# A change to a kernel

A Trainium2 kernel in raw Bass. Each change is traced through the code before it is run; then its result is given, and at the end why.

## The inputs

From the reference program:

~~~python
D_MODEL = 2048
BATCH = 1
SEQ = 512
DEPTH = 1
DEC_BATCH = 8
DEC_SEQ = 4
PAST_LEN = 4096
PAGE_SIZE = 128
D_MIX = D_MODEL
D_POOL = D_MIX // 2
POOL_WINDOWS = (2, 4, 8, 16)
POOL_GROUP = D_POOL // len(POOL_WINDOWS)
MAX_WIN = max(POOL_WINDOWS)
POOL_STATE = MAX_WIN - 1
D_SGU = D_MIX - D_POOL
SGU_HEADS = 8
SGU_HEAD_DIM = D_SGU // SGU_HEADS
CHUNK = 128
D_IN = D_POOL + 2 * D_SGU
MEM_LEN = 256
MEM_HEADS = 4
MEM_HEAD_DIM = D_MODEL // MEM_HEADS
PEER_HEADS = 8
PEER_N_KEYS = 128
PEER_N_EXPERTS = PEER_N_KEYS * PEER_N_KEYS
PEER_QUERY_DIM = 256
PEER_HALF = PEER_QUERY_DIM // 2
PEER_TOPK = 16
PEER_BLOCK = 128
ALPHA = (2.0 * DEPTH) ** 0.25
BETA = (8.0 * DEPTH) ** -0.25
LN_EPS = 1e-5
kernel_name = "hybrid_pool_sgu_peer_mem_decode_step"
_drawn_inputs = setup_inputs
def setup_inputs(seed: int = 0) -> dict:
    key = jax.random.key(seed)
    ks = jax.random.split(key, 32)
    def nrm(k, shape, scale=1.0):
        return jax.random.normal(k, shape, dtype=jnp.float32) * scale
    L, D = DEPTH, D_MODEL
    return {
        'x_prompt': nrm(ks[0], (BATCH, SEQ, D)),
        'x_sample': nrm(ks[1], (DEC_BATCH, DEC_SEQ, D)),
        'mem_prompt': nrm(ks[2], (BATCH, MEM_LEN, D)),
        'cache_pool': nrm(ks[3], (L, DEC_BATCH, POOL_STATE, D_POOL)),
        'cache_mem_k': nrm(ks[4], (L, DEC_BATCH, MEM_LEN, MEM_HEADS, MEM_HEAD_DIM)),
        'cache_mem_v': nrm(ks[5], (L, DEC_BATCH, MEM_LEN, MEM_HEADS, MEM_HEAD_DIM), BETA),
        'w_in': nrm(ks[6], (L, D, D_IN), D ** -0.5),
        'pool_w': nrm(ks[7], (L, len(POOL_WINDOWS), POOL_GROUP, POOL_GROUP), POOL_GROUP ** -0.5),
        'pool_scale': 1.0 + nrm(ks[8], (L, D_POOL), 0.02),
        'sgu_ln_g': 1.0 + nrm(ks[9], (L, D_SGU), 0.02),
        'sgu_ln_b': nrm(ks[10], (L, D_SGU), 0.02),
        'sgu_w': nrm(ks[11], (L, SGU_HEADS, CHUNK, CHUNK), CHUNK ** -0.5),
        'sgu_b': 1.0 + nrm(ks[12], (L, SGU_HEADS, CHUNK), 0.02),
        'w_out': nrm(ks[13], (L, D_MIX, D), BETA * D_MIX ** -0.5),
        'ln1_g': 1.0 + nrm(ks[14], (L, D), 0.02),
        'ln1_b': nrm(ks[15], (L, D), 0.02),
        'w_mq': nrm(ks[16], (L, D, D), D ** -0.5),
        'w_mk': nrm(ks[17], (L, D, D), D ** -0.5),
        'w_mv': nrm(ks[18], (L, D, D), BETA * D ** -0.5),
        'w_mo': nrm(ks[19], (L, D, D), BETA * D ** -0.5),
        'ln2_g': 1.0 + nrm(ks[20], (L, D), 0.02),
        'ln2_b': nrm(ks[21], (L, D), 0.02),
        'peer_wq': nrm(ks[22], (L, D, PEER_HEADS * PEER_QUERY_DIM), D ** -0.5),
        'peer_subkeys': nrm(ks[23], (L, 2, PEER_N_KEYS, PEER_HALF), PEER_HALF ** -0.5),
        'peer_u': nrm(ks[24], (L, PEER_N_EXPERTS, D), D ** -0.5),
        'peer_v': nrm(ks[25], (L, PEER_N_EXPERTS, D), BETA),
        'ln3_g': 1.0 + nrm(ks[26], (L, D), 0.02),
        'ln3_b': nrm(ks[27], (L, D), 0.02),
    }
def setup_inputs(seed=0):
    import zlib
    import numpy as np
    out = dict(_drawn_inputs(seed))
    spreads = {}
    factors = {'sgu_ln_g': 7.86,
     'sgu_ln_b': 8.426,
     'sgu_b': 2.792,
     'ln3_g': 24.166,
     'ln3_b': 23.602,
     'pool_scale': 3.002}
    for name, (base, spread) in spreads.items():
        noise = np.random.default_rng([zlib.crc32(name.encode()), seed]).standard_normal(out[name].shape)
        drawn = base * np.exp(spread * noise) if base else spread * noise
        out[name] = __import__('jax').numpy.asarray(drawn.astype(out[name].dtype))
    for name, factor in factors.items():
        out[name] = (out[name] * factor).astype(out[name].dtype)
    return out
~~~

## The kernel

This version passes the check below. Parts that the changes do not touch are left out, as marked.

~~~python
from contextlib import ExitStack
import concourse.bass as bass
from concourse import mybir
ALU = mybir.AluOpType
ACT = mybir.ActivationFunctionType
AX = mybir.AxisListType
F32 = mybir.dt.float32
FR = mybir.dt.float32r
U32 = mybir.dt.uint32
P = 128
D = 2048
KC = D // P
# ... lines 13 to 16 left out
T = SEQ + NS
# ... lines 18 to 22 left out
SH = 8
MEM = 256
MT = MEM // P
# ... lines 26 to 45 left out
MK0, MV0, V0, U0, A0, WO0, MQ0, MO0, WQ0, NPANEL = 0, 16, 32, 40, 48, 56, 72, 88, 104, 120
BASE = 16512
XB = KC * T * 4
H_HI, H_LO, Y_HI, Y_LO = (BASE + n * XB for n in range(4))
RAW = BASE + 4 * XB
W_HI = RAW + 2 * D * 4
W_LO = W_HI + 2 * D * 4
# ... lines 53 to 55 left out
def program(nc, a, o):
    ctx = ExitStack()
    with ctx:
# ... lines 59 to 71 left out
        raw = at("raw", RAW, [P, 2, KC, P])
        w_hi = at("w_hi", W_HI, [P, 2, KC, P], FR)
        w_lo = at("w_lo", W_LO, [P, 2, KC, P], FR)
# ... lines 75 to 100 left out
        streams = [(MK0, row_blocks(a["w_mk"][0]), 0, 16), (MV0, row_blocks(a["w_mv"][0]), 0, 16),
                   (V0, w_in, 16, 8), (U0, w_in, 8, 8), (A0, w_in, 0, 8),
                   (WO0, panels(a["w_out"][0]), 0, 16), (MQ0, panels(a["w_mq"][0]), 0, 16),
                   (MO0, panels(a["w_mo"][0]), 0, 16), (WQ0, panels(a["peer_wq"][0]), 0, 16)]
        raw_in = [sem("raw_in0"), sem("raw_in1")]
        hi_ready = sem("hi_ready")
        lo_ready = sem("lo_ready")
        panel_done = sem("panel_done")
# ... lines 109 to 141 left out
        def pe_panel(pe, u, x_hi, x_lo, first=False, n=T, middle=None):
            s = u[1]
            pe.wait_ge(lo_ready, u[0] + 1)
# ... lines 145 to 147 left out
            for k in range(KC):
                if middle is not None and k == KC // 2:
                    middle()
                for w, x in ((w_hi, x_hi), (w_hi, x_lo), (w_lo, x_hi)):
                    for b, t0, t1 in parts:
                        last = nc.tensor.matmul(pp[s][:, b, 0:t1 - t0], w[:, s, k, :], x[:, k, t0:t1],
                                                start=(k == 0 and w is w_hi and x is x_hi),
                                                stop=(k == KC - 1 and w is w_lo))
            last.then_inc(panel_done, 1)
        def act_split(act, u, first=False):
            s = u[1]
            act.wait_ge(raw_in[s], u[2])
            if not first:
                act.wait_ge(panel_done, u[0] - 1)
            nc.scalar.activation(w_hi[:, s], raw[:, s], ACT.Copy).then_inc(hi_ready, 1)
        def act_split_ahead(act, u):
            s = u % 2
            act.wait_ge(raw_in[s], num(u)[2])
            act.wait_ge(panel_done, u - 2 - s)
            nc.scalar.activation(wx_hi[s][:, :, :], raw[:, s], ACT.Copy).then_inc(hi_ready, 1)
        def dve_split_ahead(dve, u):
            s = u % 2
            dve.wait_ge(hi_ready, u + 1)
            nc.vector.tensor_tensor(wx_lo[s][:, :, :], raw[:, s], wx_hi[s][:, :, :].bitcast(F32),
                                    ALU.subtract).then_inc(lo_ready, 1)
        def dve_split(dve, u):
            s = u[1]
            dve.wait_ge(hi_ready, u[0] + 1)
            nc.vector.tensor_tensor(w_lo[:, s], raw[:, s], w_hi[:, s].bitcast(F32),
                                    ALU.subtract).then_inc(lo_ready, 1)
        def num(u):
            return (u, u % 2, 16 * (u // 2 + 1))
# ... lines 180 to 182 left out
        def pairs(eng, u0, n, body, skip_first=0, skip_last=0, issued=0):
            for c in range(issued, skip_first):
                body(num(u0 + c), c)
            if n - skip_first - skip_last >= 2:
                assert skip_first % 2 == 0
                with eng.Fori(skip_first // 2, (n - skip_last) // 2) as i:
                    for d in range(2):
                        body(in_loop(u0, i, d), i * 2 + d)
            for c in range(n - skip_last, n):
                body(num(u0 + c), c)
# ... lines 193 to 219 left out
        def dve_norm(dve, nm, buf, lo_out=None, hi=None, after=None):
            nm.wait(dve, "mu_out", 1)
            for c in range(nm.n):
                nc.vector.tensor_tensor(buf[:, c, :], buf[:, c, :], flat(mu[:, :, :]), ALU.subtract).then_inc(nsem["xc"], 1)
# ... lines 224 to 226 left out
        def dve_apply(dve, nm, buf, lo_out=None, hi=None, after=None, less=False):
            nm.wait(dve, "std", 1)
            nc.vector.reciprocal(rs[:, :, :], rs[:, :, :])
            dve.drain()
            for c in range(nm.n + 2):
                if c < nm.n:
                    if c >= 2:
                        nm.wait(dve, "ya", c - 1)
                    if less:
                        nc.vector.tensor_tensor(buf[:, c, :], buf[:, c, :], flat(mu[:, :, :]), ALU.subtract)
                        dve.drain()
                    nc.vector.tensor_tensor(yt[:, c % 2, :], buf[:, c, :], flat(rs[:, :, :]), ALU.mult)\
                        .then_inc(nsem["yt"], 1)
                if lo_out is not None and c >= 2:
                    k = c - 2
                    nm.wait(dve, "hi", k + 1)
                    nc.vector.tensor_tensor(lo_out[:, k, :], ya[:, k % nm.slots, :], hi[:, k, :].bitcast(F32),
                                            ALU.subtract).then_inc(nsem["used"], 1)
# ... lines 245 to 255 left out
        def act_summed(act, u0, nm, split):
# ... lines 257 to 265 left out
            pairs(act, u0, KC, body, skip_first=4)
# ... lines 267 to 273 left out
        def dve_less_shift(nm, c, buf=r):
            nc.vector.tensor_tensor(buf[:, c, :], buf[:, c, :], flat(mu[:, :, :]), ALU.subtract).then_inc(nsem["xc"], 1)
        def dve_variance(dve, nm):
# ... lines 277 to 279 left out
            dve.drain()
            for b in range(2):
                last = nc.vector.scalar_tensor_tensor(rs[:, b, :], pt[b][:, 0:HT], EPS, rs[:, b, :], ALU.add, ALU.subtract)
# ... lines 283 to 287 left out
        row_tiles = [(a["mem_prompt"][0, t * P:(t + 1) * P, :], P, mem_hi, mem_lo, t * P) for t in range(MT)] + \
# ... lines 289 to 291 left out
        def row_views(m, part):
            _, rn, hi, lo, t0 = row_tiles[m // NG]
# ... lines 294 to 301 left out
        st = at("st", Y_HI + SH * T * 4, [P, SH, T])
# ... lines 303 to 433 left out
        xr = at("xr", H_HI, [P, KC, T])[:, :, 0:S]
        xs_r = at("xs_r", H_LO, [P, KC, T])[:, :, 0:S]
        ident_r = at("ident_r", CST + 1024, [P, P], FR)
        eix = at("eix", TMP + 20288, [P, P], U32)
        gw0 = at("gw0", TMP + 20800, [P, P])
        eixs = at("eixs", TMP + 21312, [P, NS], U32)
        gws = at("gws", TMP + 21440, [P, NS])
        s_s = at("s_s", TMP + 21568, [P, NS])
        wrs = at("wrs", TMP + 21696, [P, NS])
        alpha_s = at("alpha_s", TMP + 21824, [P, 8])
        rst = at("rst", TMP + 21856, [P, 5, 8])
        est = at("est", CST + 512, [NS, P], U32)
        gst = at("gst", CST + 1024, [NS, P])
        s_0 = at("s_0", CST + 512, [P, P])
        wr0 = at("wr0", CST + 1024, [P, P])
        gbuf = [at(f"gbuf{n}", Y_HI + 8192 * n, [P, D]) for n in range(NG_BUF)]
        row_g, row_b = gbuf[0], gbuf[1]
        fold = [None, gbuf[2], gbuf[3], gbuf[4]]
        y_row = [gbuf[2], gbuf[3], gbuf[4]]
        junk = gbuf[5]
        xr_done, xr_out = sem("xr_done"), sem("xr_out")
        smp_in = sem("smp_in")
        gath_in = [sem(f"gath_in{n}") for n in range(NG_BUF)]
        step_done, s_ge = sem("step_done"), sem("s_ge")
        tail_in, folded, rt_done, row_ready = sem("tail_in"), sem("folded"), sem("rt_done"), sem("row_ready")
        ln_act, ln_dve, out_done = sem("ln_act"), sem("ln_dve"), sem("out_done")
        ACT_LN = {x: n + 1 for n, x in enumerate("sum0 sq0 std0 sum1 sq1 std1 sum2 sum3 sq2 std2 sum4 sq3 std3 sq4 std4".split())}
        DVE_LN = {x: n + 1 for n, x in enumerate("mean0 var0 mean1 var1 mean2 mean3 var2 mean4 var3 var4".split())}
        U_S, U_0, V_S, V_0 = 0, NS, NS + P, 2 * NS + P
        NSTEP = 2 * (NS + P)
        def gate_columns(eng, column):
            for ht in range(2 * ND):
                i0 = PICK // 2 + 2 * ht
                if ht == 0:
                    for i in range(2):
                        for d in range(2):
                            column(i0 + i, d, (ht, i, d))
                else:
                    with eng.Fori(0, 2) as i:
                        for d in range(2):
                            column(i + i0, d, (ht, i, d))
        def group(gate, g):
            ht, i, d = gate
            return i * 8 + (16 * ht + 4 * d + g), i * 32 + (16 * d + 4 * g)
        @block.sync
        def _(sp):
            def rows_load(n):
                src, rn = row_tiles[n][:2]
                if n >= 3 and row_slot[n] < 3:
                    sp.wait_ge(tr_done, NG * (n - 2 if n < 6 else 3))
                sp.dma_start(rows[0:rn, row_slot[n], :], src).then_inc(row_in[row_slot[n]], 16)
            def panel_load(view, c0):
                def load(u, c):
                    if not isinstance(u[0], int) or u[0] >= 2:
                        sp.wait_ge(lo_ready, u[0] - 1)
                    sp.dma_start(raw[:, u[1]], view[:, :, c + c0, :]).then_inc(raw_in[u[1]], 16)
                return load
            panel_load(streams[0][1], 0)(num(0), 0)
            for n in range(2):
                rows_load(n)
            panel_load(streams[0][1], 0)(num(1), 1)
            for u0, view, c0, n in streams:
                load = panel_load(view, c0)
                if u0 == MK0:
                    for c in range(2, 6):
                        load(num(u0 + c), c)
                    for m in range(2, len(row_tiles) - 1):
                        rows_load(m)
                    pairs(sp, u0, n, load, skip_first=6, issued=6)
                elif u0 == V0:
                    for c in range(2):
                        load(num(u0 + c), c)
                    rows_load(len(row_tiles) - 1)
                    pairs(sp, u0, n, load, skip_first=2, issued=2)
                elif u0 == MO0:
                    sp.wait_ge(panel_done, MQ0 + 3)
                    for b in range(DB):
                        if b >= 2:
                            sp.wait_ge(kr_tr, AH * (b - 1))
                        sp.dma_start(kv[:, b % 2], a["cache_mem_k"][0, b].rearrange("(t p) h d -> p t (h d)", p=P))\
                            .then_inc(kv_in[b % 2], 16)
                        if b == 2:
                            sp.wait_ge(kt_stored, 16)
                            sp.wait_ge(nat_stored[1], 16)
                            for x in range(2):
                                sp.dma_start(ktp[x][:, :, :], k_scr[8 * x:8 * x + 8].rearrange("c p m -> p c m")).then_inc(kvp_in, 16)
                    for b in range(DB):
                        if b < 2:
                            sp.wait_ge(kr_tr, AH * (DB - 1 + b))
                        for m in range(MT):
                            if b >= 2:
                                sp.wait_ge(sv_done, MT * (b - 2) + m + 1)
                            sp.dma_start(kv[:, b % 2, m, :],
                                         a["cache_mem_v"][0, b, m * P:(m + 1) * P].rearrange("p h d -> p (h d)"))\
                                .then_inc(v_in[b % 2][m], 16)
                        if b == 1:
                            sp.wait_ge(ks_done, DB * AH)
                            sp.wait_ge(kvp_in, 32)
                            for x in range(2):
                                sp.dma_start(vp[x][:, :], o["v"][0, 0, x * P:(x + 1) * P].rearrange("p h d -> p (h d)"))\
                                    .then_inc(kvp_in, 16)
                    sp.wait_ge(sv_done, MT * DB)
                    for c in range(2):
                        load(num(u0 + c), c)
                    pairs(sp, u0, n, load, skip_first=2, issued=2)
                else:
                    pairs(sp, u0, n, load)
            uv = a["peer_ut"]
            vv = a["peer_v"][0].rearrange("(b p) (s d) -> s b p d", p=P, s=2)
            gv = g_scr.rearrange("h p (q i) t -> q p h i t", i=4)
            def u_load(i, d, h, free=None):
                if free is not None:
                    sp.wait_ge(t_lo, free)
                sp.dma_start(u_raw[:, d, h * HD:(h + 1) * HD], uv[i * 2 + d][:, h * HD:(h + 1) * HD])\
                    .then_inc(u_in[d][h], 16)
            def next_u(i, d, h):
                u_load(i + 1, d, h, i * 4 + (2 * d + h + 1))
            def s_store(i, d):
                sp.wait_ge(ge_done, i * 2 + (d + 1))
                sp.dma_start(s_scr[i * 2 + d], fg[:, d, :]).then_inc(f_stored[d], 16)
            def p_store(b):
                sp.wait_ge(gm_done, gated_count(b))
                sp.dma_start(p_scr[b // 4][:, b % 4, :], fs[:, b % 4, :]).then_inc(f_stored[b % 4], 16)
            def fours_part(x, q, k, n):
                for dst, i in ((g4, q),) + (((a4, k),) if k is not None else ()):
                    sp.dma_start(dst[x][:, 2 * n:2 * n + 2, :, :], gv[i][:, 2 * n:2 * n + 2]).then_inc(g4_in[x], 16)
            def v_load(s, b, d, free=None):
                if free is not None:
                    sp.wait_ge(lo_done, free)
                sp.dma_start(v_raw[:, d, :], vv[s, b]).then_inc(val_in[d], 16)
            def p_load(k, x, free=None):
                if free is not None:
                    sp.wait_ge(lo_done, free)
                sp.dma_start(p_f[x][:, :, :], p_scr[k]).then_inc(p_in[x], 16)
            for d in range(2):
                sp.wait_ge(lo_ready, NPANEL - 1 + d)
# ... lines 570 to 672 left out
        def _(pe):
            mm, turn = nc.tensor.matmul, nc.tensor.transpose
            pe.wait_ge(ident_ready, 3)
            def row_turns(n):
                pe.wait_ge(row_in[row_slot[n]], 16 * row_use[n])
                rn = row_tiles[n][1]
# ... lines 679 to 689 left out
            def memory_rows(st, k):
                u = 16 * st + k
                pe.wait_ge(lo_ready, u + 1)
                for bank in range(8):
                    m, g = bank // 4, bank % 4
                    if st == 1 and k == 0:
                        pe.wait_ge(evacuated, 2 * (bank + 1))
                    for x, w in ((mem_hi, w_hi), (mem_hi, w_lo), (mem_lo, w_hi)):
                        last = mm(kv_bank[bank], x[:, k, m * P:(m + 1) * P],
                                  w[:, u % 2, 4 * g:4 * g + 4, :].rearrange("p c n -> p (c n)"),
                                  start=(k == 0 and x is mem_hi and w is w_hi), stop=(k == KC - 1 and x is mem_lo))
                last.then_inc(panel_done, 1)
# ... lines 702 to 704 left out
            for st in range(2):
                for k in range(KC):
                    memory_rows(st, k)
            for n in range(MT, len(row_tiles)):
                row_turns(n)
            pe.wait_ge(evacuated, V0)
            for g in range(8):
                if g < 4:
                    pe.wait_ge(tr_free, NG * len(row_tiles) - 3 + g)
# ... lines 714 to 749 left out
            def behind_norm(u0, nm):
                pe.wait_ge(evacuated, u0)
                for k in range(KC):
                    nm.wait(pe, "used", k + 1)
                    for s in range(3):
                        if k == 0:
                            pe.wait_ge(lo_ready, u0 + s + 1)
                        hi, lo = ((w_hi[:, s, k, :], w_lo[:, s, k, :]) if s < 2 else (wx_hi[0][:, k, :], wx_lo[0][:, k, :]))
# ... lines 758 to 764 left out
                        if k == KC - 1:
                            last.then_inc(panel_done, 1)
            def fourth_panel(u0, ks):
                pe.wait_ge(lo_ready, u0 + 4)
# ... lines 769 to 773 left out
                if ks[-1] == KC - 1:
                    last.then_inc(panel_done, 1)
# ... lines 776 to 799 left out
            summed(V0, 8, h_hi, h_lo, vt, sgu_norm)
# ... lines 801 to 820 left out
            pairs(pe, U0, 8, lambda u, c: pe_panel(pe, u, h_hi, h_lo))
# ... lines 822 to 850 left out
            def out_part(s, ks, first=False, last=False):
                for k in ks:
                    for w, x in ((w_hi, y_hi), (w_hi, y_lo), (w_lo, y_hi)):
                        for b in range(2):
                            one = mm(pp[s][:, b, 0:HT], w[:, s, k, :], x[:, k, b * HT:(b + 1) * HT],
                                     start=(first and k == ks[0] and w is w_hi and x is y_hi),
                                     stop=(last and k == ks[-1] and w is w_lo))
                if last:
                    one.then_inc(panel_done, 1)
            pe.wait_ge(ysp_lo, SH)
            pe.wait_ge(lo_ready, WO0 + 1)
            pe.wait_ge(pp_lo, 4)
            out_part(0, list(range(8, 16)) + list(range(4)), first=True)
            pe.wait_ge(lo_ready, WO0 + 2)
# ... lines 865 to 875 left out
            pairs(pe, MQ0, 16, lambda u, c: pe_panel(pe, u, h_hi, h_lo), skip_first=4, issued=4)
# ... lines 877 to 1055 left out
                last.then_inc(ijt_done, 1)
            gate_columns(pe, column)
            with pe.Fori(PICK // 2 + 4 * ND, NK // 2) as i:
                for d in range(2):
                    column(i, d)
            pe.wait_ge(g_out, 16 * 2 * ND)
            def values(s, i, d):
                m = i * 4 + (s * NK + d)
                b = i * 4 + d if isinstance(i, int) else None
                pe.wait_ge(lo_done, i * 8 + 2 * (s * NK + d + 1))
                for c in range(8):
                    if b == 0 and s == 1:
                        pe.wait_ge(acc_done, c + 1)
                    elif b == 0 and c == 4:
                        pe.wait_ge(sc_out, 2 * PH)
                    elif b == 0 and c == 6:
                        pe.wait_ge(ge_done, NK)
                    for w, x in ((v_hi, p_hi), (v_hi, p_lo), (v_lo, p_hi)):
                        last = mm(acc_bank(c), w[:, d, c * P:(c + 1) * P], x[:, d, :],
                                  start=(b == 0 and w is v_hi and x is p_hi), stop=(b == NK - 1 and w is v_lo))
                    if b == NK - 1:
                        last.then_inc(vd_done, 1)
                if b != NK - 1:
                    last.then_inc(vm_done, 1)
            for s in range(2):
                for d in range(4):
                    values(s, 0, d)
                with pe.Fori(1, NK // 4 - 1) as i:
                    for d in range(4):
                        values(s, i, d)
                for d in range(4):
                    values(s, NK // 4 - 1, d)
            pe.wait_ge(acc_done, KC)
            for t in range(ND):
                banks = [pl[:, 0], pl[:, 1], pt[0], pt[1]] if t == 1 else [turn_bank(g) for g in range(4)]
                if t == 2:
                    pe.wait_ge(ln_act, ACT_LN["sum2"])
                for c in range(KC):
                    last = turn(banks[c // 4][:, c % 4 * P:(c % 4 + 1) * P], r[:, c, S + t * P:S + (t + 1) * P], ident[:, :])
                last.then_inc(rt_done, 1)
        @block.scalar
        def _(act):
            f = nc.scalar.activation
            def next_split(u):
                if isinstance(u[0], int):
                    act_split(act, num(u[0] + 1), first=u[0] + 1 < 2)
                else:
                    v = u[0] + 1
                    act_split(act, (v, 1 - u[1], u[2] + 16 * u[1]))
            def panel(use, split=True):
                def body(u, c):
                    if split:
                        next_split(u)
                    act.wait_ge(panel_done, u[0] + 1)
                    use(u, c)
                return body
            def rows_out(n):
                for m in range(n * NG, (n + 1) * NG):
                    act.wait_ge(tr_done, m + 1)
                    ps, hi = row_views(m, 0)
                    f(hi, ps, ACT.Copy).then_inc(tr_hi, 1)
            act_split(act, num(0), first=True)
# ... lines 1118 to 1124 stand in the diff
                        c0 = bank % 4 * 512 + half * MEM
                        f(kv_nat[st][:, bank // 4, c0:c0 + MEM], kv_bank[bank][:, half * MEM:(half + 1) * MEM], ACT.Copy)\
                            .then_inc(evacuated, 1)
            for n in range(MT, len(row_tiles)):
                rows_out(n)
            for g in range(8):
                act.wait_ge(kvt_done, g + 1)
                f(k_t[:, 2 * g:2 * g + 2, :], kv_bank[g % 4].rearrange("p (c m) -> p c m", c=2), ACT.Copy).then_inc(kvn_ready, 1)
            def vt_use(u, c):
                f(vt[:, c, :].rearrange("p (b t) -> p b t", b=2), pp[u[1]][:, :, 0:HT],
                  ACT.Gelu_apprx_tanh).then_inc(evacuated, 1)
            act.wait_ge(nat_stored[1], 16)
            pairs(act, V0, 8, panel(vt_use))
            act.wait_ge(nat_stored[0], 16)
            act.wait_ge(kt_stored, 16)
            act.wait_ge(const_in, 16 * 7)
            act_norm(act, sgu_norm, sln_g, sln_b, vt)
            def u_use(u, c):
                if not isinstance(u[0], int) or c >= 2:
                    act.wait_ge(y_ready, c - 1)
                f(ug[:, u[1], :].rearrange("p (b t) -> p b t", b=2), pp[u[1]][:, :, 0:HT],
                  ACT.Gelu_apprx_tanh).then_inc(evacuated, 1)
                act.wait_ge(y_ready, c + 1)
                f(y_hi[:, c + SH, :], yf[:, u[1], :], ACT.Copy).then_inc(ysp_hi, 1)
            act.wait_ge(st_ready, SH)
            pairs(act, U0, 8, panel(u_use), skip_first=2)
            def mixed_out(g):
                act.wait_ge(pm_done, g + 1)
                for c in range(2):
                    f(yp[:, c, 0:SEQ], pl[:, c, :], ACT.Copy, scale=pscale[:, 2 * g + c:2 * g + c + 1])
                    f(yp[:, c, SEQ:T], pt[0][:, c * NS:(c + 1) * NS], ACT.Copy,
                      scale=pscale[:, 2 * g + c:2 * g + c + 1]).then_inc(yp_ready, 1)
                for c in range(2):
                    act.wait_ge(yp_ready, 2 * g + c + 1)
                    f(y_hi[:, 2 * g + c, :], yp[:, c, :], ACT.Copy).then_inc(pp_hi, 1)
            act_split(act, num(A0 + 1))
            for g in range(4):
                for c in range(2):
                    act.wait_ge(panel_done, A0 + 2 * g + c + 1)
                    if g == 0 and c == 0:
                        act.wait_ge(ysp_lo, SH)
                    if g == 2:
                        act.wait_ge(pm_done, 1)
                    f(dp[g][:, c, :].rearrange("p (b t) -> p b t", b=2), pp[c][:, :, 0:HT], ACT.Copy)\
                        .then_inc(evacuated, 1)
                    act_split(act, num(A0 + 2 * g + c + 2))
                if g >= 1:
                    mixed_out(g - 1)
                act.wait_ge(at_done, g + 1)
                if g == 0:
                    act.wait_ge(pool_made, 4)
                else:
                    act.wait_ge(d_ready, g)
                    act.wait_ge(an_out, 16 * (DB + 1) * g)
                for c in range(2):
                    last = f(es[:, c, :, 1:16], pt[1][:, c * P:c * P + DB * STATE].rearrange("p (b s) -> p b s", b=DB), ACT.Copy)
                last.then_inc(es_ready, 1)
                f(an[:, :, :], pt[1][0:STATE + NS, 2 * P:4 * P].rearrange("p (c n) -> p c n", c=2), ACT.Copy).then_inc(an_ready, 1)
            mixed_out(3)
            def split_behind(u):
                if not (isinstance(u[0], int) and u[0] == WO0):
                    next_split(u)
# ... lines 1187 to 1193 left out
            for c, bank in enumerate((pp[0], pp[1], pl, pt2)):
                if c == 3:
                    act_split(act, num(MQ0 + 4))
                act.wait_ge(panel_done, MQ0 + c + 1)
                f(qt[:, c, :].rearrange("p (b t) -> p b t", b=2), two_banks(bank), ACT.Copy).then_inc(evacuated, 1)
            pairs(act, MQ0, 14, panel(q_use), skip_first=4, issued=4)
            panel(q_use)(num(MQ0 + 14), 14)
            panel(q_use, split=False)(num(MQ0 + 15), 15)
            for n in range(DB * AH):
# ... lines 1203 to 1205 left out
                else:
                    act.wait_ge(panel_done, MO0)
# ... lines 1208 to 1257 left out
            act_summed(act, MO0, norm2, next_split)
# ... lines 1259 to 1273 left out
            for c, (bank, q) in enumerate(((pp[0], q2[:, 0, :]), (pp[1], q2[:, 1, :]), (pl, q2x[:, :]))):
                act.wait_ge(panel_done, WQ0 + c + 1)
# ... lines 1276 to 1278 left out
            act.wait_ge(panel_done, WQ0 + 4)
# ... lines 1280 to 1285 left out
            act.wait_ge(panel_done, WQ0 + 5)
# ... lines 1287 to 1290 left out
            pairs(act, WQ0, 14, panel(wq_use), skip_first=6, issued=6)
# ... lines 1292 to 1303 left out
            def column(i, d, gate=None):
                first = isinstance(i, int) and i == 0 and d == 0
                for g in range(4):
                    if g % 2 == 0:
                        if first:
                            act.wait_ge(panel_done, NPANEL)
# ... lines 1310 to 1408 left out
                values(1, j)
            def row_sum(t, parts):
                for k, (src, c0, c1) in enumerate(parts):
                    dst = junk[0:src.shape[0], :] if t < 2 else y_row[t - 2][:, c0:c1]
                    if t < 2:
                        dst = dst.rearrange("p (c n) -> p c n", n=P)
                    last = f(dst, src, ACT.Copy, accum_out=rst[0:src.shape[0], t, k:k + 1])
                last.then_inc(ln_act, 1)
            def row_square(t, src):
                act.wait_ge(ln_dve, DVE_LN[f"mean{t}"])
                n = src.shape[0]
                dst = junk[0:n, :]
                if t < 2:
                    dst = dst.rearrange("p (c n) -> p c n", n=P)
                f(dst, src, ACT.Square, bias=rst[0:n, t, 3:4], accum_out=rst[0:n, t, 4:5]).then_inc(ln_act, 1)
            def row_std(t, n):
                act.wait_ge(ln_dve, DVE_LN[f"var{t}"])
                f(rst[0:n, t, 5:6], rst[0:n, t, 5:6], ACT.Sqrt).then_inc(ln_act, 1)
            for n in range(8):
                values(1, NK // 8 - 1, n, n + 1)
                if n == 0:
                    act.wait_ge(step_done, NSTEP)
                    row_sum(0, [(xr, 0, D)])
                elif n == 1:
                    row_square(0, xr)
                elif n == 2:
                    row_std(0, P)
                elif n == 4:
                    act.wait_ge(folded, 3)
                    row_sum(1, [(xs_r[0:NS], 0, D)])
                elif n == 5:
                    row_square(1, xs_r[0:NS])
            row_std(1, NS)
            def tile_sum(t):
                act.wait_ge(rt_done, t + 1)
                parts = [(pl[:, :, :].rearrange("p x n -> p (x n)"), 0, HD), (pt[0][:, :], HD, HD + 512),
                         (pt[1][:, :], HD + 512, D)] if t == 1 else \
                        [(pp[x][:, :, :].rearrange("p x n -> p (x n)"), x * HD, (x + 1) * HD) for x in range(2)]
                row_sum(2 + t, parts)
            def tile_norm(t):
                row_square(2 + t, y_row[t][:, :])
                row_std(2 + t, P)
            tile_sum(0)
            tile_sum(1)
            tile_norm(0)
            tile_sum(2)
            tile_norm(1)
            tile_norm(2)
        @block.vector
        def _(dve):
            tt, ts, stt, copy = (nc.vector.tensor_tensor, nc.vector.tensor_scalar,
                                 nc.vector.scalar_tensor_tensor, nc.vector.tensor_copy)
            def split_next(u):
                dve_split(dve, (u[0] + 1, 1 - u[1], None))
            dve.wait_ge(const_ready, 2)
            for w, n in enumerate(WINDOWS):
                ts(inv_n[:, w, :], cnt[:, :], float(n), None, ALU.min)
            dve.drain()
            nc.vector.reciprocal(inv_n[:, :, :], inv_n[:, :, :])
            def rows_lo_out(n):
                for m in range(n * NG, (n + 1) * NG):
                    dve.wait_ge(tr_hi, m + 1)
# ... lines 1471 to 1480 stand in the diff
            def gate_of_head(c):
                if 1 <= c <= SH:
                    h = c - 1
                    sgu_norm.wait(dve, "used", c)
                    if h >= 2:
                        dve.wait_ge(s_done, h - 1)
                    copy(vn[:, h % 2], pt[0][:, :].rearrange("p (t d) -> p t d", t=NT))
                    copy(vns[:, h, :], pt[1][0:NS, 0:P]).then_inc(vn_ready, 1)
                if c >= 2:
                    h = c - 2
                    dve.wait_ge(s_done, h + 1)
                    tt(st[:, h, 0:SEQ].rearrange("p (t i) -> p t i", t=NT),
                       pp[h % 2][:, 0, :].rearrange("p (t i) -> p t i", t=NT),
                       sgu_bias[:, h:h + 1, :].to_broadcast([P, NT, P]), ALU.add)
                    tt(st[:, h, SEQ:T].rearrange("p (b i) -> p b i", b=DB),
                       pp[h % 2][:, 1, 0:NS].rearrange("p (b i) -> p b i", b=DB),
                       sgu_bias[:, h:h + 1, 0:DS].to_broadcast([P, DB, DS]), ALU.add).then_inc(st_ready, 1)
            dve.wait_ge(side_in, 32)
            dve_norm(dve, sgu_norm, vt, after=gate_of_head)
            def u_use(u, c):
                split_next(u)
                dve.wait_ge(evacuated, u[0] + 1)
                if not isinstance(u[0], int) or c >= 2:
                    dve.wait_ge(ysp_hi, c - 1)
                tt(yf[:, u[1], :], ug[:, u[1], :], st[:, c, :], ALU.mult).then_inc(y_ready, 1)
                dve.wait_ge(ysp_hi, c + 1)
                tt(y_lo[:, c + SH, :], yf[:, u[1], :], y_hi[:, c + SH, :].bitcast(F32), ALU.subtract).then_inc(ysp_lo, 1)
            dve.drain()
            pairs(dve, U0, 8, u_use, skip_first=2)
            def mixed_lo(g):
                for c in range(2):
                    dve.wait_ge(pp_hi, 2 * g + c + 1)
                    if g == 3 and c == 1:
                        dve.wait_ge(pm_done, 4)
                    tt(y_lo[:, 2 * g + c, :], yp[:, c, :], y_hi[:, 2 * g + c, :].bitcast(F32), ALU.subtract)\
                        .then_inc(pp_lo, 1)
            dve_split(dve, num(A0 + 1))
            for g, w in enumerate(WINDOWS):
                for c in range(2):
                    dve_split(dve, num(A0 + 2 * g + c + 2))
                if g >= 1:
                    mixed_lo(g - 1)
                d_g = dp[g]
                dve.wait_ge(ep_ready, g + 1)
                dve.wait_ge(es_ready, g + 1)
                src, srcs = ep, es
                step, n = 1, 0
                while step < w:
                    dst, dsts = ((fa, fas), (fb, fbs))[n % 2]
                    lo = 2 * step - 1
                    tt(dst[:, :, lo:], src[:, :, lo:], src[:, :, lo - step:16 + SEQ - step], ALU.add)
                    tt(dsts[:, :, :, lo:], srcs[:, :, :, lo:], srcs[:, :, :, lo - step:20 - step], ALU.add)
                    dve.drain()
                    src, srcs, step, n = dst, dsts, 2 * step, n + 1
                for c in range(2):
                    stt(d_g[:, c, SEQ:T].rearrange("p (b s) -> p b s", b=DB), srcs[:, c, :, 16:20], 1.0 / w,
                        es[:, c, :, 16:20], ALU.mult, ALU.subtract)
                stt(d_g[:, :, 16:SEQ], src[:, :, 32:], 1.0 / w, ep[:, :, 32:], ALU.mult, ALU.subtract)
                tt(d_g[:, :, 0:16], src[:, :, 16:32], inv_n[:, g:g + 1, :].to_broadcast([P, 2, 16]), ALU.mult)
                dve.drain()
                tt(d_g[:, :, 0:16], d_g[:, :, 0:16], ep[:, :, 16:32], ALU.subtract).then_inc(d_ready, 1)
            mixed_lo(3)
            def residual(nm, u, c):
                if not (isinstance(u[0], int) and u[0] == WO0):
                    split_next(u)
                dve.wait_ge(panel_done, u[0] + 1)
                tt(yt[:, u[1], :], h_hi[:, c, :].bitcast(F32), h_lo[:, c, :].bitcast(F32), ALU.add)
                dve.drain()
                stt(r[:, c, :].rearrange("p (b t) -> p b t", b=2), yt[:, u[1], :].rearrange("p (b t) -> p b t", b=2),
                    ALPHA, pp[u[1]][:, :, 0:HT], ALU.mult, ALU.add).then_inc(evacuated, 1)
                dve.drain()
# ... lines 1552 to 1556 left out
            def residual_norm(u0, nm):
                pairs(dve, u0, KC, lambda u, c: residual(nm, u, c), skip_first=2)
                dve_split(dve, num(u0 + KC + 1))
# ... lines 1560 to 1563 left out
            dve.drain()
            residual_norm(WO0, norm1)
            pairs(dve, MQ0, 14, lambda u, c: split_next(u), skip_first=4, issued=3)
            split_next(num(MQ0 + 14))
            def query_window(b):
# ... lines 1569 to 1572 left out
                copy(qs[:, b % 2, :, 0, DS * b:DS * (b + 1)], q_b)
                dve.drain()
                tt(qs[:, b % 2, :, 1, DS * b:DS * (b + 1)], q_b, qs[:, b % 2, :, 0, DS * b:DS * (b + 1)].bitcast(F32),
                   ALU.subtract).then_inc(window_ready, 1)
            dve.wait_ge(pool_made, 6)
            tt(fold2[:, :], ident[0:2 * NS, 0:NS], ident[0:2 * NS, NS:2 * NS], ALU.add)
# ... lines 1579 to 1581 left out
            for n in range(DB * AH):
# ... lines 1583 to 1587 left out
                tt(kr_lo[n % 3][:, :, :], (pt2, pl)[n % 2][:, :, :].rearrange("p x (c m) -> p (x c) m", c=2),
                   kr_hi[n % 3][:, :, :].bitcast(F32), ALU.subtract).then_inc(kr_d, 1)
            dve.wait_ge(folded_two, 1)
            nc.vector.tensor_reduce(smx[:, 0, :], pl[0:NS, :, :].rearrange("p x (y m) -> p (x y) m", y=2), AX.X, ALU.max)
            dve.drain()
            ts(smx[:, 1, :], smx[:, 0, :], -ASCALE, None, ALU.mult).then_inc(ss_max, 1)
            def sample_norm():
                dve.wait_ge(ss_exp, AH)
                nc.vector.reciprocal(smx[:, 3, :], smx[:, 2, :])
                dve.drain()
                tt(ssm[:, :, :], ssm[:, :, :], smx[:, 3, :].rearrange("p (h m) -> p h m", m=1).to_broadcast([NS, AH, MEM]),
                   ALU.mult).then_inc(ss_p, 1)
            def prob_window(u):
# ... lines 1601 to 1605 left out
                copy(pw2[:, m, :, 0, DS * b:DS * (b + 1)], p_b)
                dve.drain()
                tt(pw2[:, m, :, 1, DS * b:DS * (b + 1)], p_b, pw2[:, m, :, 0, DS * b:DS * (b + 1)].bitcast(F32),
                   ALU.subtract).then_inc(window_ready, 1)
            def value_lo(u):
                dve.wait_ge(vs_h, u + 1)
                b, m = u // MT, u % MT
                tt(vs_lo[:, b % 2, m, :], kv[:, b % 2, m, :], vs_hi[:, m, :].bitcast(F32), ALU.subtract).then_inc(vs_l, 1)
            def prompt_max(n):
# ... lines 1615 to 1618 left out
                dve.drain()
                ts(pst[:, n % 2, 1, :], pst[:, n % 2, 0, :], -ASCALE, None, ALU.mult).then_inc(ps_max, 1)
            def prompt_norm(n):
                dve.wait_ge(ps_exp, 2 * (n + 1))
                nc.vector.reciprocal(pst[:, n % 2, 3, :], pst[:, n % 2, 2, :])
                dve.drain()
                tt(pr[n % 2][:, :, :], pr[n % 2][:, :, :],
# ... lines 1626 to 1643 left out
            copy(v_two[:, HD:D].rearrange("p (x n) -> p x n", x=2), pl[0:2 * NS, :, :]).then_inc(two_ready, 1)
            for c in range(KC):
                dve.wait_ge(po_hi, c + 1)
                tt(y_lo[:, c, 0:SEQ], pl[:, c % 2, :], y_hi[:, c, 0:SEQ].bitcast(F32), ALU.subtract).then_inc(po_lo, 1)
                if c == 10:
                    dve_split(dve, num(MO0))
                if c == 1:
                    dve.wait_ge(so_hi, 1)
                    tt(y_lo[:, :, SEQ:T], pp[1][:, 1, :].rearrange("p (c t) -> p c t", c=KC), y_hi[:, :, SEQ:T].bitcast(F32),
                       ALU.subtract).then_inc(so_lo, 1)
# ... lines 1654 to 1656 left out
            def top16(vals, spare, best, where, between=lambda: None):
                for t in range(NT1):
                    mx(best[:, t, 0:8], vals[:, t, :])
                dve.drain()
# ... lines 1661 to 1665 left out
                dve.drain()
# ... lines 1667 to 1669 left out
                dve.drain()
# ... lines 1671 to 1674 left out
            def pick(h):
# ... lines 1676 to 1679 left out
                dve.drain()
                nc.vector.tensor_single_scalar(ab_u[:, 0], fi[:, :, :], 4, ALU.logical_shift_right)
                nc.vector.tensor_single_scalar(ab_u[:, 1], fi[:, :, :], 15, ALU.bitwise_and)
                dve.drain()
                copy(ab_f[:, :], ab_u[:, :]).then_inc(fin_ready, 1)
                next_rows()
                dve.drain()
# ... lines 1687 to 1689 left out
                tt(eq[:, :, :, :, :].rearrange("p x t k y -> p (x t k) y"),
# ... lines 1691 to 1693 left out
            def half_list(c, between=lambda: None):
# ... lines 1695 to 1697 left out
                dve.drain()
                copy(sif[:, h, p], si[:, h, p]).then_inc(sif_ready, 1)
            def rows_lo(i, d, h):
                dve.wait_ge(t_hi, i * 4 + (2 * d + h + 1))
                tt(ut_lo[:, d, 8 * h:8 * h + 8, :], u_raw[:, d, h * HD:(h + 1) * HD].rearrange("p (c i) -> p c i", c=8),
                   ut_hi[:, d, 8 * h:8 * h + 8, :].bitcast(F32), ALU.subtract).then_inc(t_lo, 1)
# ... lines 1704 to 1710 left out
            for c in range(3):
                split_next(num(WQ0 + 3 + c))
                half_list(c)
            half_list(3)
            for c in range(6, 2 * PH - 1):
                split_next(num(WQ0 + c))
# ... lines 1717 to 1726 left out
            dve.drain()
            gw4 = gw[:, :, :].rearrange("p t (h k) -> p (t h) k", k=TOPK)
            copy(sums[:, 0, :], gw4[:, :, 0:1].rearrange("p n k -> p (n k)"))
            dve.drain()
            tt(gw4, gw4, sums[:, 0, :].rearrange("p (n k) -> p n k", k=1).to_broadcast([P, 40, TOPK]), ALU.subtract)\
                .then_inc(g_sub, 1)
            eq4 = eq[:, :, :, :, :].rearrange("p x t k y -> p (x t) k y")
            tt(eq4, eq4, sif[:, PH - 1].rearrange("p x t (k y) -> p (x t) k y", k=1).to_broadcast([P, 2 * NT1, TOPK, TOPK]),
               ALU.mult)
            for w in (8, 4, 2):
                dve.drain()
                tt(eq4[:, :, :, 0:w], eq4[:, :, :, 0:w], eq4[:, :, :, w:2 * w], ALU.add)
            dve.drain()
            tt(ij[:, :, :, (PH - 1) * TOPK:PH * TOPK].rearrange("p x t k -> p (x t) k"),
# ... lines 1741 to 1743 left out
            dve.drain()
            nc.vector.reciprocal(sums[:, 1, :], sums[:, 0, :])
            dve.drain()
            tt(gw4, gw4, sums[:, 1, :].rearrange("p (n k) -> p n k", k=1).to_broadcast([P, 40, TOPK]), ALU.mult)
            next_rows(4, 2 * (PICK + 1))
            dve.wait_ge(xr_done, 8)
            dve.drain()
            copy(gw0[:, :], gw[:, 0, :])
            copy(gst[:, :], gw[0:NS, NT, :])
            stt(eix[:, :], ij[:, 0, 0, :], float(NK), ij[:, 1, 0, :], ALU.mult, ALU.add)
            stt(est[:, :], ij[0:NS, 0, NT, :], float(NK), ij[0:NS, 1, NT, :], ALU.mult, ALU.add).then_inc(gw_ready, 1)
            copy(sums[:, 0, 0:1], sums[:, 1, 0:1]).then_inc(gw_ready, 1)
            dve.wait_ge(ijt_out, 3)
            def one_hot(n):
# ... lines 1758 to 1763 left out
                tt(oh[:, s, 1, :, :], k_all, of(0), ALU.is_equal)
                tt(oh[:, s, 0, :, :], k_all, of(1), ALU.is_equal)
                dve.drain()
                tt(oh[:, s, 1, :, :], oh[:, s, 1, :, :], of(2), ALU.mult).then_inc(oh_ready, 1)
# ... lines 1768 to 1775 left out
            def step():
                n = done[0]
                done[0] += 1
                if n == V_S:
                    dve.wait_ge(s_ge, 1)
                    dve.wait_ge(iota_ready, 5)
                    tt(wrs[:, :], wrs[:, :], gws[:, :], ALU.mult)
                    ts(xs_r, xs_r, alpha_s[:, 0:1], None, ALU.mult)
                    dve.drain()
                elif n == V_0:
                    dve.wait_ge(s_ge, 2)
                    tt(wr0[:, :], wr0[:, :], gw0[:, :], ALU.mult)
                    ts(xr, xr, ALPHA, None, ALU.mult)
                    dve.drain()
# ... lines 1790 to 1799 left out
            def gated(b):
# ... lines 1801 to 1804 left out
                tt(by_half, by_half, g4[k % 2][:, :, b % 4, :], ALU.mult).then_inc(gm_done, 1)
            def ahead_gated(q):
# ... lines 1807 to 1810 left out
                tt(by_half, by_half, a4[k % 2][:, :, q % 4, :], ALU.mult).then_inc(gm_done, 1)
            def v_split(m):
                dve.wait_ge(hi_done, 2 * m + 1)
                tt(v_lo[:, m % 4, :], v_raw[:, m % 4, :], v_hi[:, m % 4, :].bitcast(F32), ALU.subtract).then_inc(lo_done, 1)
            def p_split(m):
                dve.wait_ge(hi_done, 2 * m + 2)
                tt(p_lo[:, m % 4, :], p_f[m // 4 % 2][:, m % 4, :], p_hi[:, m % 4, :].bitcast(F32), ALU.subtract).then_inc(lo_done, 1)
# ... lines 1818 to 1843 left out
            def mean_of(t, n, parts):
                dve.wait_ge(ln_act, ACT_LN[f"sum{t}"])
                x = rst[0:n, t]
                for k in range(1, parts):
                    tt(x[:, 0:1], x[:, 0:1], x[:, k:k + 1], ALU.add)
                    dve.drain()
# ... lines 1850 to 1858 left out
            def row_bias(t, n, x, bias):
                dve.drain()
# ... lines 1861 to 1866 left out
            def add_fold(k):
# ... lines 1868 to 1870 left out
                tt(xs_r[0:NS], xs_r[0:NS], by_chunk(fold[k][0:NS, :]), ALU.add).then_inc(folded, 1)
# ... lines 1872 to 1891 left out
            for m in range(2, 2 * NK):
# ... lines 1893 to 1899 left out
                if 4 <= m < 4 + KC:
                    tt(r[:, m - 4, S:S + N], h_hi[:, m - 4, S:S + N].bitcast(F32), h_lo[:, m - 4, S:S + N].bitcast(F32),
# ... lines 1902 to 1919 left out
        def _(pool):
# ... lines 1921 to 1985 left out
            pool.wait_ge(panel_done, MO0)
            g.memset(qs[:, :, :, :, :].bitcast(F32), 0.0).then_inc(pool_made, 1)
            g.memset(pw2[:, :, :, :, :].bitcast(F32), 0.0).then_inc(pool_made, 1)
            pool.wait_ge(panel_done, WQ0)
# ... lines 1990 to 2084 left out
~~~

## The check

Each version is built for the chip and then run in the instruction-level simulator with its race detector on. The run must end, and the outputs must be finite and agree with the reference within bounds. A version can fail by a data race, a semaphore race, a deadlock, NaN or inf, wrong values, a read of memory that it has not written, or a refusal by the build. The simulator fills memory that was never written with NaN and refuses most reads of bytes that still belong to an earlier tile.

## Change 1, to the kernel above

~~~diff
--- before.py
+++ after.py
@@ -1118,7 +1118,7 @@
             for n in range(MT):
                 rows_out(n)
             for st in range(2):
-                pairs(act, 16 * st, 16, lambda u, c: next_split(u), skip_first=2 if st == 0 else 0)
+                pairs(act, 16 * st, 16, lambda u, c: next_split(u), skip_first=2, issued=st)
                 act.wait_ge(panel_done, 16 * (st + 1))
                 for bank in range(8):
                     for half in range(2):
@@ -1471,10 +1471,15 @@
                     ps, hi = row_views(m, 0)
                     _, lo = row_views(m, 1)
                     tt(lo, ps, hi.bitcast(F32), ALU.subtract).then_inc(tr_free, 1)
+            dve_split(dve, num(0))
             for n in range(MT):
                 rows_lo_out(n)
-            dve_split(dve, num(0))
-            pairs(dve, 0, V0, lambda u, c: split_next(u))
+            pairs(dve, MK0, 16, lambda u, c: split_next(u))
+            dve.wait_ge(raw_in[1], num(MV0 + 1)[2])
+            dve.wait_ge(panel_done, MV0)
+            copy(w_hi[:, 1], raw[:, 1]).then_inc(hi_ready, 1)
+            dve_split(dve, num(MV0 + 1))
+            pairs(dve, MV0, 16, lambda u, c: split_next(u), skip_first=2, issued=1)
             for n in range(MT, len(row_tiles)):
                 rows_lo_out(n)
             pairs(dve, V0, 8, lambda u, c: split_next(u))
~~~

### Trace

1. The hunks in order.
- ACT, memory stage: the `st == 1` pass becomes `skip_first=2, issued=st`, so body c=0 is no longer issued. It touches `raw`, `w_hi`, `hi_ready`.
- DVE: `dve_split(dve, num(0))` moves ahead of `rows_lo_out(0..1)`. It touches `w_lo[:, 0]`, `lo_ready`.
- DVE: `pairs(dve, 0, V0, ...)` is cut into an MK0 run, a hand-made unit 17 (`copy(w_hi[:, 1], raw[:, 1])` incrementing `hi_ready`, then `dve_split(17)`), and an MV0 run with `skip_first=2, issued=1`.

2. Which units does ACT still split? `next_split` makes unit u+1. Unit 0 is explicit. For st=0, `issued=0` runs c=0, 1 and then `Fori(1, 8)` for c=2..15: units 1..16. For st=1, `range(1, 2)` runs c=1 alone, unit 18; the loop then gives 19..32. Unit 17 is the only one missing, and DVE's copy supplies it. The total of `hi_ready` stays 33 by the end of the stage, so later constants still count correctly.

3. Which units does DVE split? Unit 0, then MK0 c=0..15: 1..16. Then 17 by hand. Then c=1 from `num(17)`: unit 18, slot 1-1=0; the loop gives 19..32. `lo_ready` is incremented in unit order by one engine. No unit is doubled or missing.

4. Can the moved unit 0 hang? It waits `hi_ready >= 1`, given by `act_split(act, num(0), first=True)`, which ACT issues ahead of its `rows_out` loop and which waits only for `raw_in[0] >= 16`. SP issues that load first. The row work does not feed that split, so the move closes.

5. Are the copy's buffers free and filled? Load 17 goes to slot 1 after `sp.wait_ge(lo_ready, 16)`, and `num(17)[2]` is 16*9 = 144. Load 19, the next on `raw_in[1]`, waits `lo_ready >= 18`, after split 17, so 144 means load 17. `panel_done >= 16` means panel 15, last reader of `w_hi[:, 1]`, is finished. The next writer, ACT unit 19, waits `panel_done >= 18`, which needs panel 17. The raw and weight slots are guarded against other engines. The operands are SBUF on both sides, and fp32 to FR is the form used by `copy(qs[...])`, so the copy is legal.

6. Does the new chain deadlock? Panel 15 needs `lo_ready >= 16`, given by DVE unit 15. Panel 16 needs `lo_ready >= 17`, plus ACT's evacuations, which wait only for `panel_done >= 16`. The copy needs neither of those evacuations. Panel 17 needs `lo_ready >= 18`, given by DVE after the copy. No cycle.

7. Which increment meets `dve.wait_ge(hi_ready, 18)` in `dve_split(17)`? DVE's unit 16 split waited `hi_ready >= 17`, so ACT units 0..16 are counted. Two increments may come next: the copy's, on DVE, and ACT unit 18's. Is ACT unit 18 held behind the copy? Its waits are `raw_in[0] >= 160` and `panel_done >= 17`. Load 18 waits `lo_ready >= 17`, DVE unit 16. Panel 16 waits `lo_ready >= 17` as well. Both trace back to unit 16, which comes before the copy on DVE; neither depends on the copy having completed. Nothing else between ACT's evacuations and unit 18 waits for DVE.

8. So ACT unit 18 can raise `hi_ready` from 17 to 18 while the copy is pending or in flight, and the wait then passes on the wrong increment. That wait is also the only guard between the copy and the subtract that reads `w_hi[:, 1]`; there is no `dve.drain()` between them. The Trainium skill's Vector engine page says the per-op DRAIN does not make a same-engine read-after-write safe without a semaphore. In likely timing the copy wins, since panel 16 is long and follows evacuations, but timing is not an ordering.

9. Later waits: DVE unit 18 waits `hi_ready >= 19`, which needs both increments, so the exposure is at 18. Before the change ACT alone raised `hi_ready` over this stage, in queue order, so each threshold named one increment.

10. The ranking: the unordered pair of `hi_ready` increments from ACT and DVE exists on every schedule as a missing order, and comes first. The data race on `w_hi[:, 1]` is its consequence. Wrong values would need the unlikely timing. Slots, counts and progress hold. The forecast is a semaphore race at `hi_ready >= 18`.

Verdict before the run: it fails with a semaphore race (chance of passing: 10 in 100).

### Result

The version failed with a semaphore race.

~~~text
SemaphoreRace: Activation (I-10977) increments semaphore 102:hi_ready from 18 to 19 and is not ordered after DVE (I-13622)'s wait for it >= 18, which can be met by DVE (I-13620) (incremented it to 18) and also by this update: on hardware the wait may pass after either.
~~~

## Trying a fix

Step 7 found it: Activation (I-10977) is ACT's unit 18 split, DVE (I-13620) the copy for unit 17, and DVE (I-13622) the subtract in `dve_split(dve, num(MV0 + 1))`, waiting `hi_ready >= 18`. ACT must first wait for that subtract's increment, `lo_ready >= 18`.

~~~diff
--- before.py
+++ after.py
@@ -1119,4 +1119,6 @@
                 rows_out(n)
             for st in range(2):
+                if st == 1:
+                    act.wait_ge(lo_ready, MV0 + 2)
                 pairs(act, 16 * st, 16, lambda u, c: next_split(u), skip_first=2, issued=st)
                 act.wait_ge(panel_done, 16 * (st + 1))
~~~

The eighteenth `lo_ready` increment comes from DVE's unit 17 subtract, so ACT's unit 18 increment now follows the wait for 18, which only the copy can meet. ACT's new wait stands after its evacuations, while unit 17 needs only its load and `panel_done >= 16`, so no cycle arises. Later thresholds keep their counts. The remaining risk is a fault elsewhere in the reordered DVE work that this message hid. Chance of passing: 90 in 100.

The patched version passed the check.

The run confirms that the wait closes the reported race and that no deadlock results; the patched version was not run on a chip. It cures the fault: ACT's unit 18 increment is now ordered after DVE's wait for 18. DVE keeps unit 17 and its early unit 0. Given up is the possible overlap of ACT's unit 18 split with DVE's unit 17 copy and subtract. The try's "ACT must first wait for that subtract's increment" is stricter than needed: an order after the copy's increment would also do, for example `act.wait_ge(hi_ready, MV0 + 2)` in the same place, which was not run. A semaphore of its own for the copy, also not run, would need `dve_split(17)` to wait on it and the later `hi_ready` thresholds to be one lower.

## Why change 1 failed

For a wait for at least a count, an increment that it did not count is safe when it is ordered after the wait, or after the increments that the wait counted. ACT's unit 18 was ordered after neither. Before the change one engine's queue order protected this wait.

A chip could be harmed: if the wait passed early, the subtract could read `w_hi[:, 1]` stale. The stale read itself is not run.

The trace in hindsight. The forecast before the run was right. Step 7 decided it, by finding that ACT's unit 18 depends on unit 16's split but not on the copy, and step 8 drew the ambiguous wait from that. Steps 2 and 3 rest on `in_loop`, which is left out, for the unit numbers inside the loops. Step 8's "In likely timing the copy wins" held in the simulated run, whose message has the copy's increment to 18 before ACT's from 18 to 19; for a chip it stays a guess. The second fault named, the race on `w_hi[:, 1]`, has no message of its own; in the patched version the wait for 18 needs the copy's increment, so it guards that read. The passing run also bears out steps 4 and 6, which found no deadlock, for the schedule with the added wait.

To carry over. When one unit of a counted stream moves to another engine but keeps incrementing the same semaphore, check for each wait whether the old engine's next increment can supply the awaited count before the moved one; if it can, order that increment after the consumer's wait or after the increments which that wait is meant to count.
